# Modulated attention, product-key routing layer, and two mixer and feed-forward layers

A Trainium2 kernel in Tile, and a series of changes to it. Each change is traced through the code, then its result is given.

The kernel forms twelve 512-column modulation blocks with `mod_mm`, spread between its first projections and attention, which adds eight matmuls over four 32-partition groups and writes `modT`. It normalises and transposes the input and context rows into `xT`, modulates them into a high and a low float32r part, and projects them with three matmuls per product (`mm3`) into PSUM tiles of `pacc`. Differential and grouped attention follow, then a routed layer over 128 x 128 keys, then `NL` layers of attention, spectral mixing and a gated feed-forward. TensorE writes the PSUM tiles of `pacc` and `pps` (four slots each), ScalarE and VectorE empty them, and DMA queues stream weights into `raw`, which `split` divides into `whi` and `wlo`. Tile places the semaphores from its record of reads and writes, and a tile waits for a slot of its tag until all users of an earlier tile are done.

## The inputs

The reference program's inputs, by name, type and shape:

~~~text
x: float32 [1, 256, 1024]
c: float32 [1, 1024]
ctx: float32 [1, 256, 1024]
c_ctx: float32 [1024]
w_mod: float32 [1, 1024, 6144]
b_mod: float32 [1, 6144]
norm1_g: float32 [1, 1024]
norm2_g: float32 [1, 1024]
w_in: float32 [1, 1024, 2304]
w_out: float32 [1, 1024, 1024]
diff_lq1: float32 [1, 64]
diff_lk1: float32 [1, 64]
diff_lq2: float32 [1, 64]
diff_lk2: float32 [1, 64]
diff_subln_g: float32 [1, 128]
gqa_q_norm_g: float32 [1, 64]
gqa_k_norm_g: float32 [1, 64]
peer_wq: float32 [1, 1024, 2048]
peer_subkeys: float32 [1, 8, 2, 128, 128]
peer_u: float32 [1, 16384, 1024]
peer_v: float32 [1, 16384, 1024]
final_norm_g: float32 [1024]
norm1_2: float32 [2, 1024]
w_in_2: float32 [2, 1024, 1280]
w_fourier_2: float32 [2, 512, 512]
b_fourier_2: float32 [2, 512]
q_norm_2: float32 [2, 64]
k_norm_2: float32 [2, 64]
sink_2: float32 [2, 8]
g_fourier_out_2: float32 [2, 512]
g_attn_out_2: float32 [2, 512]
w_o_2: float32 [2, 1024, 1024]
norm2_2: float32 [2, 1024]
w_up_2: float32 [2, 1024, 5632]
conv_w_2: float32 [2, 3, 5632]
conv_b_2: float32 [2, 5632]
w_down_2: float32 [2, 2816, 1024]
~~~

## The kernel

This version passes the check below. Parts that the changes do not touch are left out, as marked.

~~~python
import math
from contextlib import ExitStack
import concourse.bass as bass
import concourse.tile as tile
from concourse import mybir
from concourse._compat import with_exitstack
F32 = mybir.dt.float32
F32R = mybir.dt.float32r
BF16 = mybir.dt.bfloat16
U32 = mybir.dt.uint32
AF = mybir.ActivationFunctionType
OP = mybir.AluOpType
AX = mybir.AxisListType
PSUM = bass.MemoryType.PSUM
D = 1024
T = 256
NL = 2
NFT = 22
EPS = 1e-6
PRIO = 100
NEG = -3.0e38
MASK = -(2.0 ** 127)
COLS = {}
_o = 0
for _n, _w in (("cc", 16), ("norm1_g", 8), ("bmod", 48), ("norm2_g", 8), ("subln", 1), ("norm1_2", 16), ("norm2_2", 16),
               ("gfo", 8), ("gao", 8), ("conv_w", NL * 44 * 3), ("conv_b", NL * 44)):
    COLS[_n] = (_o, _w)
    _o += _w
NCOLS = _o
ROWS = {}
_o = 0
for _n, _w in (("gqn", 64), ("gkn", 64), ("lq1", 64), ("lk1", 64), ("lq2", 64), ("lk2", 64),
               ("qn2", 128), ("kn2", 128), ("sink", 16)):
    ROWS[_n] = (_o, _w)
    _o += _w
NROWS = _o
CONST = {}
_o = 0
for _n, _w in (("ident", 128), ("iota", 128), ("rope_a_c", 128), ("rope_a_s", 128), ("rope_b_c", 128),
               ("rope_b_s", 128), ("mask", 256)):
    CONST[_n] = (_o, _w)
    _o += _w
NCONST = _o
@with_exitstack
def tile_kernel(ctx: ExitStack, tc: tile.TileContext, x_in, ctx_in, cols_in, rows_in, fin_in, bf_in, const_in,
                dft_in, w_mod, w_in, w_out, wq, skT_in, u_in, v_in, wu2, wqkv2, wf2, wo2, wup2, wdn2, out, dbg=None):
    nc = tc.nc
    dbg = dbg or {}
    ve, sc, te, gp, sy = nc.vector, nc.scalar, nc.tensor, nc.gpsimd, nc.sync
    cp = ctx.enter_context(tc.tile_pool(name="cp", bufs=1))
    sm = ctx.enter_context(tc.tile_pool(name="sm", bufs=4))
    dp = ctx.enter_context(tc.tile_pool(name="dp", bufs=1, space=bass.MemoryType.DRAM))
    RW = "tile"
    pacc = ctx.enter_context(tc.tile_pool(name="pacc", bufs=4, space=PSUM))
    pps = ctx.enter_context(tc.tile_pool(name="pps", bufs=4, space=PSUM))
    def dump(name, ap):
        if name in dbg:
            sy.dma_start(dbg[name], ap)
    cols = cp.tile([128, NCOLS], F32, name="cols")
    cst = cp.tile([128, NCONST], F32, name="cst")
    x_dram = dp.tile([128, 2, D], F32, name="x_dram")
    sy.dma_start(cols[:, 0:72], cols_in[:, 0:72])
    sy.dma_start(cst[:, 0:128], const_in[:, 0:128])
    def col(n, i=0, w=1):
        o, _ = COLS[n]
        return cols[:, o + i:o + i + w]
    def con(n):
        o, w = CONST[n]
        return cst[:, o:o + w]
    ident = con("ident")
    halfneg = cp.tile([128, 16], F32, name="halfneg")
    ve.memset(halfneg, -0.5)
    junk = cp.tile([128, 512], BF16, name="junk")
    cur = {}
    def streams(pool, nraw, nsplit):
        cur["pool"], cur["raw"], cur["split"] = pool, nraw, nsplit
    def load_raw(src, shape=None, tag="raw", bufs=None, q=None):
        raw = cur["pool"].tile([128, 1024], F32, name="raw", tag=tag, bufs=bufs or cur["raw"])
        dst = raw if shape is None else raw.rearrange("p (a b) -> p a b", a=shape)
        (q or sy).dma_start(dst, src)
        return raw
    def split(raw):
        hi = cur["pool"].tile([128, 1024], F32R, name="whi", bufs=cur["split"])
        lo = cur["pool"].tile([128, 1024], F32R, name="wlo", bufs=cur["split"])
        with tc.high_priority(PRIO):
            sc.activation(hi, raw, AF.Copy)
            ve.tensor_tensor(lo, raw, hi.bitcast(F32), op=OP.subtract)
        return hi, lo
    def load_w(src, shape=None):
        return split(load_raw(src, shape))
    def mm3(ps, whi, wlo, mhi, mlo, start, stop):
        te.matmul(ps, whi, mhi, start=start, stop=False)
        te.matmul(ps, whi, mlo, start=False, stop=False)
        te.matmul(ps, wlo, mhi, start=False, stop=stop)
    def rows_acc(accs, kts, weights, shi, slo, tail=2):
        last = len(kts) - 1
        def part(i, wt, t):
            hi, lo = wt
            for n in range(2):
                mm3(accs[t, n], shi(kts[i], t), slo(kts[i], t), hi[:, n * 512:(n + 1) * 512],
                    lo[:, n * 512:(n + 1) * 512], i == 0, i == last)
# ... lines 102 to 109 left out
    def new_accs():
        return {(t, n): pacc.tile([128, 512], F32, name="acc") for t in range(2) for n in range(2)}
    def rstd_of(ss, n, width):
        ms = sm.tile([128, 16], F32, name="ms")
        r = sm.tile([128, 16], F32, name="rs")
        ve.tensor_scalar(ms[:, :n], ss, 1.0 / width, EPS, op0=OP.mult, op1=OP.add)
        gp.tensor_tensor(r[:, :n], ms[:, :n], halfneg[:, :n], op=OP.pow)
        return r[:, :n]
    def chunk_sq(ss4, x3, t, n):
        sc.activation(junk, x3[:, t, n * 512:(n + 1) * 512], AF.Square, scale=1.0 / 32.0,
                      accum_out=ss4[:, 2 * t + n:2 * t + n + 1])
    def new_ss():
        return sm.tile([128, 4], F32, name="ss4")
    def rstd_halves(ss4):
        ms = sm.tile([128, 16], F32, name="ms")
        r = sm.tile([128, 16], F32, name="rs")
        ve.scalar_tensor_tensor(ms[:, 0:2], ss4[:, 0:4:2], EPS, ss4[:, 1:4:2], op0=OP.add, op1=OP.add)
        gp.tensor_tensor(r[:, :2], ms[:, :2], halfneg[:, :2], op=OP.pow)
        return r[:, :2]
    def diags(r, n):
        dg = sm.tile([128, 4, 128], F32, name="dg", bufs=1)
        for i in range(n):
            ve.tensor_scalar(dg[:, i, :], ident, r[:, i:i + 1], None, op0=OP.mult)
        return dg
    def transpose_split(pool, src, nb, dhi, dlo, scale, shift=None, diag=None):
        for b0 in range(0, nb, 2):
            ps = pps.tile([128, 2, T], F32, name="ps")
# ... lines 137 to 143 left out
            if shift is not None:
                hf = pool.tile([128, 2, T], F32, name="hf", bufs=2)
# ... lines 146 to 164 left out
    def scale_rows(dst, src, r, off, n):
        for c in range(off, off + n, 512):
            ve.tensor_scalar(dst[:, 0, c:c + 512], src[:, 0, c:c + 512], r[:, 0:1], None, op0=OP.mult)
            sc.activation(dst[:, 1, c:c + 512], src[:, 1, c:c + 512], AF.Copy, scale=r[:, 1:2])
    def norm_T(xn, x3, r, dhi, dlo, pool, scale, shift=None):
        scale_rows(xn, x3, r, 0, D)
        transpose_split(pool, lambda t, b: xn[:, t, b * 128:(b + 1) * 128], 8, dhi, dlo, scale, shift)
    def rope(pool, dst, src, tabc, tabs, H, a, half):
        s4 = src.rearrange("p (h a z i) -> p h a z i", h=H, a=a, z=2)
        t2 = pool.tile([128, 512], F32, name="rt2", bufs=1)[:, :H * 64]
        t1 = pool.tile([128, 512], F32, name="rt1", bufs=1)[:, :H * 64]
        t24 = t2.rearrange("p (h a z i) -> p h a z i", h=H, a=a, z=2)
        tb = tabs.rearrange("p (a z i) -> p a z i", a=a, z=2)
        ve.tensor_tensor(t1.rearrange("p (h d) -> p h d", h=H), src.rearrange("p (h d) -> p h d", h=H),
                         tabc.unsqueeze(1).to_broadcast([128, H, 64]), op=OP.mult)
        for z in range(2):
            for ai in range(a):
                ve.tensor_tensor(t24[:, :, ai, z, :], s4[:, :, ai, 1 - z, :],
                                 tb[:, ai, z, :].unsqueeze(1).to_broadcast([128, H, half]), op=OP.mult)
        t13 = t1.rearrange("p (h d) -> p h d", h=H)
        t23 = t2.rearrange("p (h d) -> p h d", h=H)
        ve.tensor_tensor(dst, t13, t23, op=OP.add)
    def gain_tab(pool, gain, tc_, ts_, a, half, name):
        c = pool.tile([128, 2, 64], F32, name=name + "c")
        s = pool.tile([128, 2, 64], F32, name=name + "s")
        ve.tensor_tensor(c, tc_.rearrange("p (t d) -> p t d", t=2), gain.unsqueeze(1).to_broadcast([128, 2, 64]), op=OP.mult)
        for ai in range(a):
            for z in range(2):
                o = (ai * 2 + z) * half
                g = (ai * 2 + 1 - z) * half
                ve.tensor_tensor(s[:, :, o:o + half], ts_.rearrange("p (t d) -> p t d", t=2)[:, :, o:o + half],
                                 gain[:, g:g + half].unsqueeze(1).to_broadcast([128, 2, half]), op=OP.mult)
        return c, s
    def head_rstd(pool, src, H):
        sq = pool.tile([128, 512], F32, name="sq", bufs=1)[:, :H * 64]
        sc.activation(sq, src, AF.Square)
        hs = sm.tile([128, 16], F32, name="hs")
        ve.tensor_reduce(hs[:, :H], sq.rearrange("p (h d) -> p h d", h=H), axis=AX.X, op=OP.add)
        return rstd_of(hs[:, :H], H, 64)
    def scale_heads(dst, src, r, H):
        ve.tensor_tensor(dst, src, r.unsqueeze(2).to_broadcast([128, H, 64]), op=OP.mult)
    def bcast_cols(dst, colap):
        for hh in range(2):
            ps = pps.tile([128, 4, 128], F32, name="ps")
            for b in range(4):
                te.matmul(ps[:, b, :], colap(hh * 4 + b).to_broadcast([128, 128]), ident, start=True, stop=True)
            sc.activation(dst[:, hh * 512:(hh + 1) * 512], ps, AF.Copy)
    modT = cp.tile([128, 48, 2], F32, name="modT")
    a2 = cp.tile([128, 8], F32, name="a2")
    p2s = ExitStack()
    p2 = p2s.enter_context(tc.tile_pool(name="p2", bufs=1, side="right", reuse_waits=RW))
    x1s = ExitStack()
    x_sb = x1s.enter_context(tc.tile_pool(name="x1p", bufs=1, side="right", reuse_waits=RW)).tile([128, 2, D], F32, name="x_sb")
    with ExitStack() as b1:
        streams(b1.enter_context(tc.tile_pool(name="st1", bufs=1)), 3, 2)
        p1 = b1.enter_context(tc.tile_pool(name="p1", bufs=1))
        p1w = b1.enter_context(tc.tile_pool(name="p1w", bufs=2))
        sT = p1.tile([128, 8, 32], F32, name="sT")
        gp.memset(sT, 0.0)
        sc.activation(sT[:, :, 0:2], col("cc", 0, 16).rearrange("p (k r) -> p k r", r=2), AF.Silu)
        mraw = {}
        def mod_load(n, pool, bufs, q):
            mraw[n] = []
            for j in range(4):
                raw = pool.tile([128, 2, 512], F32, name="mraw", bufs=bufs)
                q.dma_start(raw, w_mod[j * 256:(j + 1) * 256, n * 512:(n + 1) * 512].rearrange("(k p) f -> p k f", p=128))
                mraw[n].append(raw)
        def mod_mm(n):
            ps = pps.tile([128, 512], F32, name="ps")
            for kt in range(8):
                g = kt % 4
                te.matmul(ps[32 * g:32 * g + 32, :], sT[:, kt, :], mraw[n][kt // 2][:, kt % 2, :],
                          start=(kt < 4), stop=(kt >= 4))
            del mraw[n]
            mr = p1w.tile([128, 512], F32, name="mr", bufs=1)
            sc.activation(mr, ps, AF.Copy)
            ps2 = pps.tile([128, 4, 4, 32], F32, name="ps")
            for b in range(4):
                te.transpose(ps2[:, b], mr[:, b * 128:(b + 1) * 128], ident)
            m2 = sm.tile([128, 4, 2], F32, name="m2")
            ve.tensor_reduce(m2, ps2[:, :, :, 0:2].rearrange("p b g r -> p b r g"), axis=AX.X, op=OP.add)
            ve.tensor_tensor(modT[:, n * 4:(n + 1) * 4, :], m2,
                             col("bmod", n * 4, 4).unsqueeze(2).to_broadcast([128, 4, 2]), op=OP.add)
        rows = p1.tile([128, NROWS], F32, name="rows")
        def row(n):
            o, w = ROWS[n]
            return rows[:, o:o + w]
        hhi = p1.tile([128, 8, 2 * T], F32R, name="hhi")
        hlo = p1.tile([128, 8, 2 * T], F32R, name="hlo")
        acol = p1.tile([128, 8, 2], F32, name="acol")
        def project_part(accs, c0, width, js, between=None):
            kk = 1024 // width
            for j in js:
                hi, lo = load_w(w_in[j * kk * 128:(j + 1) * kk * 128, c0:c0 + width].rearrange("(k p) f -> p k f", p=128), kk)
                for t in accs:
                    for k in range(kk):
                        kt = j * kk + k
                        mm3(accs[t][:, :width], hhi[:, kt, t * 128:(t + 1) * 128], hlo[:, kt, t * 128:(t + 1) * 128],
                            hi[:, k * width:(k + 1) * width], lo[:, k * width:(k + 1) * width], kt == 0, kt == 7)
        def project(c0, width, tiles, mod=None):
            accs = {t: pacc.tile([128, 512], F32, name="acc") for t in tiles}
            n = width // 128
            project_part(accs, c0, width, range(n // 2))
            if mod is not None:
                mod_next(mod)
            project_part(accs, c0, width, range(n // 2, n))
            return accs
        def modulate(b0):
            ve.scalar_tensor_tensor(acol[:, b0:b0 + 4, :], modT[:, 8 + b0:12 + b0, :], 1.0,
                                    col("norm1_g", b0, 4).unsqueeze(2).to_broadcast([128, 4, 2]), op0=OP.add, op1=OP.mult)
            for r in range(2):
                for b in range(b0, b0 + 4):
                    z = xT[:, b, r * T:(r + 1) * T]
                    h = hhi[:, b, r * T:(r + 1) * T]
                    if b % 2 == 0:
                        ve.tensor_scalar(z, z, acol[:, b, r:r + 1], modT[:, b, r:r + 1], op0=OP.mult, op1=OP.add)
                    else:
                        sc.activation(z, z, AF.Identity, scale=acol[:, b, r:r + 1], bias=modT[:, b, r:r + 1])
                    sc.activation(h, z, AF.Copy)
                    ve.tensor_tensor(hlo[:, b, r * T:(r + 1) * T], z, h.bitcast(F32), op=OP.subtract)
        with tc.tile_pool(name="nt", bufs=1, reuse_waits=RW) as nt:
            c_sb = p2.tile([128, 2, D], F32, name="c_sb", tag="h2hi")
            sy.dma_start(x_sb, x_in.rearrange("(t p) d -> p t d", p=128))
            mod_load(2, nt, 8, sy)
            mod_load(0, nt, 8, sy)
            sy.dma_start(c_sb, ctx_in.rearrange("(t p) d -> p t d", p=128))
            xT = nt.tile([128, 8, 2 * T], F32, name="xT")
            for r, src in ((0, x_sb), (1, c_sb)):
# ... lines 293 to 297 left out
                for b0 in range(0, 8, 2):
                    ps = pps.tile([128, 2, T], F32, name="ps")
                    for b in range(2):
                        for t in range(2):
                            te.matmul(ps[:, b, t * 128:(t + 1) * 128], src[:, t, (b0 + b) * 128:(b0 + b + 1) * 128],
                                      dg[:, t, :], start=True, stop=True)
                    sc.activation(xT[:, b0:b0 + 2, r * T:(r + 1) * T], ps, AF.Copy)
                if r == 0:
                    mod_mm(2)
                    mod_mm(0)
            modulate(0)
            dk = {t: pacc.tile([128, 512], F32, name="acc") for t in range(4)}
            project_part(dk, 512, 512, (0, 1))
            mod_load(3, nt, 8, sy)
            mod_load(1, nt, 8, sy)
            mod_mm(3)
            mod_mm(1)
            modulate(4)
            sy.dma_start(rows, rows_in.partition_broadcast(128))
            sy.dma_start(cst[:, 128:], const_in[:, 128:])
            sy.dma_start(cols[:, 72:], cols_in[:, 72:])
            project_part(dk, 512, 512, (2, 3))
        dump("hhi", hhi.bitcast(F32))
        p1b = b1.enter_context(tc.tile_pool(name="p1b", bufs=1, reuse_waits=RW))
        lw = p1.tile([128, 64], F32, name="lw")
        lsum = p1.tile([128, 2], F32, name="lsum")
        lam = p1.tile([128, 1], F32, name="lam")
        for i, (a, b) in enumerate((("lq1", "lk1"), ("lq2", "lk2"))):
            ve.tensor_tensor(lw, row(a), row(b), op=OP.mult)
            ve.tensor_reduce(lsum[:, i:i + 1], lw, axis=AX.X, op=OP.add)
        sc.activation(lsum, lsum, AF.Exp)
        ve.tensor_scalar(lam, lsum[:, 0:1], lsum[:, 1:2], 0.8 - 0.6 * math.exp(0.0), op0=OP.subtract, op1=OP.add)
        gqc, gqs = gain_tab(p1, row("gqn"), con("rope_a_c"), con("rope_a_s"), 2, 16, "gq")
        gkc, gks = gain_tab(p1, row("gkn"), con("rope_a_c"), con("rope_a_s"), 2, 16, "gk")
        rac = con("rope_a_c").rearrange("p (t d) -> p t d", t=2)
        ras = con("rope_a_s").rearrange("p (t d) -> p t d", t=2)
        qz = p1b.tile([128, 4, 2, T], F32, name="qz")
        kT = p1b.tile([128, 4, 2 * T], F32, name="kT")
        gqz = p1b.tile([128, 4, 2, T], F32, name="gqz")
        gkT = p1b.tile([128, 2 * T], F32, name="gkT")
        vv = p1b.tile([128, 4, 512], F32, name="vv")
        gv = p1b.tile([128, 4, 128], F32, name="gv")
# ... lines 340 to 342 left out
        def key_slot(t):
            return t + 2 if t < 2 else t - 2
        st1 = cur["pool"]
        mod_load(4, st1, 4, sy)
        def mod_next(n):
            mod_mm(n)
            if n < 11:
                mod_load(n + 1, st1, 4, gp)
        mod_next(4)
        for t in range(4):
            raw = p1w.tile([128, 512], F32, name="praw")
            sc.activation(raw, dk[t], AF.Copy)
            if t < 2:
                q = p1w.tile([128, 8, 64], F32, name="prot")
                rope(p1w, q, raw, rac[:, t, :], ras[:, t, :], 8, 2, 16)
                qf = q.rearrange("p h d -> p (h d)")
            else:
                qf = raw
            ps = pps.tile([128, 4, 128], F32, name="ps")
# ... lines 362 to 365 left out
        accs = project(0, 512, (0, 1), 5)
        for t in range(2):
            raw = p1w.tile([128, 512], F32, name="praw")
            sc.activation(raw, accs[t], AF.Copy)
            q = p1w.tile([128, 8, 64], F32, name="prot")
            rope(p1w, q, raw, rac[:, t, :], ras[:, t, :], 8, 2, 16)
            ps = pps.tile([128, 4, 128], F32, name="ps")
            qf = q.rearrange("p h d -> p (h d)")
            for h in range(4):
                te.transpose(ps[:, h, :], qf[:, h * 128:(h + 1) * 128], ident)
            ve.tensor_scalar(qz[0:64, :, 0, t * 128:(t + 1) * 128], ps[0:64], 0.125, None, op0=OP.mult)
            sc.activation(qz[64:128, :, 1, t * 128:(t + 1) * 128], ps[64:128], AF.Copy, scale=0.125)
        mod_next(6)
        accs = project(1024, 512, (0, 1, 2, 3), 7)
        for t in range(4):
            sc.activation(vv[:, key_slot(t), :], accs[t], AF.Copy)
        mod_next(8)
        accs = project(1536, 512, (0, 1))
        for t in range(2):
            raw = p1w.tile([128, 512], F32, name="praw")
            sc.activation(raw, accs[t], AF.Copy)
            r = head_rstd(p1w, raw, 8)
            q = p1w.tile([128, 8, 64], F32, name="prot")
            rope(p1w, q, raw, gqc[:, t, :], gqs[:, t, :], 8, 2, 16)
            q2 = p1w.tile([128, 4, 2, 64], F32, name="prot2")
            ve.tensor_tensor(q2.rearrange("p j w d -> p w j d"), q.rearrange("p (w j) d -> p w j d", w=2),
                             r.rearrange("p (w j) -> p w j", w=2).unsqueeze(3).to_broadcast([128, 2, 4, 64]), op=OP.mult)
            ps = pps.tile([128, 4, 128], F32, name="ps")
            for j in range(4):
                te.transpose(ps[:, j, :], q2[:, j].rearrange("p w d -> p (w d)"), ident)
            ve.tensor_scalar(gqz[0:64, :, 0, t * 128:(t + 1) * 128], ps[0:64], 0.125, None, op0=OP.mult)
            sc.activation(gqz[64:128, :, 1, t * 128:(t + 1) * 128], ps[64:128], AF.Copy, scale=0.125)
        mod_next(9)
        accs = project(2048, 256, (0, 1, 2, 3))
        psk = pps.tile([128, 4, 128], F32, name="ps")
        for t in range(4):
            raw = p1w.tile([128, 128], F32, name="pkraw")
            sc.activation(raw, accs[t][:, 0:128], AF.Copy)
            ve.tensor_copy(gv[:, key_slot(t), :], accs[t][:, 128:256])
            r = head_rstd(p1w, raw, 2)
            k1 = p1w.tile([128, 2, 64], F32, name="pk1")
            if t < 2:
                rope(p1w, k1, raw, gkc[:, t, :], gks[:, t, :], 2, 2, 16)
            else:
                ve.tensor_tensor(k1, raw.rearrange("p (h d) -> p h d", h=2),
                                 row("gkn").unsqueeze(1).to_broadcast([128, 2, 64]), op=OP.mult)
            k2 = p1w.tile([128, 2, 64], F32, name="pk2")
            scale_heads(k2, k1, r, 2)
            te.transpose(psk[:, key_slot(t), :], k2.rearrange("p h d -> p (h d)"), ident)
        sc.activation(gkT, psk.rearrange("p a b -> p (a b)"), AF.Copy)
        mod_next(10)
# ... lines 417 to 421 left out
        o_cat = p2.tile([128, 2, D], F32, name="o_cat", tag="h2hi")
        pa = b1.enter_context(tc.tile_pool(name="pa", bufs=2))
        def softmax_p(lhsT, rhs, name):
            ps = pps.tile([128, 512], F32, name="ps")
            te.matmul(ps, lhsT, rhs, start=True, stop=True)
            m = sm.tile([128, 1], F32, name="mx")
            ve.tensor_reduce(m, ps, axis=AX.X, op=OP.max, negate=True)
            p = pa.tile([128, 512], F32, name=name, bufs=4)
            s = sm.tile([128, 1], F32, name="sm")
            sc.activation(p, ps, AF.Exp, bias=m, accum_out=s)
            r = sm.tile([128, 1], F32, name="rc", bufs=16)
            ve.reciprocal(r, s)
            return p, r
        def p_transpose(p, i):
            ps = pacc.tile([128, 4, 128], F32, name="acc")
            for k in range(4):
                te.transpose(ps[:, k, :], p[:, k * 128:(k + 1) * 128], ident)
            pt = pa.tile([128, 4, 128], F32, name="pt", bufs=3)
            if i % 2:
                sc.activation(pt, ps, AF.Copy)
            else:
                ve.tensor_copy(pt, ps)
            return pt
        for t in range(2):
            od = pacc.tile([128, 4, 128], F32, name="acc")
            for h in range(4):
                pr = [softmax_p(qz[:, h, i, t * 128:(t + 1) * 128], kT[:, h, :], "pp") for i in range(2)]
                c2 = sm.tile([128, 1], F32, name="c2")
                ve.tensor_tensor(c2, pr[1][1], lam, op=OP.mult)
                pn = pr[1][0]
                ve.tensor_scalar(pn, pn, c2, None, op0=OP.mult)
                pd = pa.tile([128, 512], F32, name="pd")
                ve.scalar_tensor_tensor(pd, pr[0][0], pr[0][1], pn, op0=OP.mult, op1=OP.subtract)
                pt = p_transpose(pd, h)
                for k in range(4):
                    te.matmul(od[:, h, :], pt[:, k, :], vv[:, k, h * 128:(h + 1) * 128], start=(k == 0), stop=(k == 3))
            of = pa.tile([128, 4, 128], F32, name="of", bufs=1)
            sc.activation(of, od, AF.Copy)
            hs = sm.tile([128, 16], F32, name="hs")
            for h in range(4):
                sc.activation(junk[:, 0:128], od[:, h, :], AF.Square, accum_out=hs[:, h:h + 1])
            r = rstd_of(hs[:, :4], 4, 128)
            ve.tensor_tensor(o_cat[:, t, 0:512].rearrange("p (h d) -> p h d", h=4), of,
                             r.unsqueeze(2).to_broadcast([128, 4, 128]), op=OP.mult)
        mod_next(11)
        for t in range(2):
            for w in range(2):
                og = pacc.tile([128, 4, 128], F32, name="acc")
                rr = sm.tile([128, 4], F32, name="rr")
# ... lines 471 to 476 left out
                ve.tensor_tensor(o_cat[:, t, 512 + w * 256:768 + w * 256].rearrange("p (j d) -> p j d", j=4),
                                 og[:, :, w * 64:(w + 1) * 64], rr.unsqueeze(2).to_broadcast([128, 4, 64]), op=OP.mult)
        dump("o_cat", o_cat)
        ve.scalar_tensor_tensor(a2, modT[:, 32:40, 0], 1.0, col("norm2_g", 0, 8), op0=OP.add, op1=OP.mult)
        s08 = p1.tile([128, 1], F32, name="s08")
        ve.tensor_scalar(s08, col("subln"), 1.0 - (0.8 - 0.6 * math.exp(0.0)), None, op0=OP.mult)
        oh = hhi[:, :, 0:T]
        ol = hlo[:, :, 0:T]
        transpose_split(pa, lambda t, b: o_cat[:, t, b * 128:(b + 1) * 128], 8, hhi, hlo,
                        lambda b: s08 if b < 4 else None)
        ss_x = new_ss()
        g1b = p1b.tile([128, D], F32, name="g1b", tag="qz")
# ... lines 489 to 492 left out
        for t in range(2):
            for n in range(2):
                tmp = pa.tile([128, 512], F32, name="gtmp")
# ... lines 496 to 500 left out
    IA = 88
    sy.dma_start(x_dram, x_sb)
    with ExitStack() as b2:
        streams(b2.enter_context(tc.tile_pool(name="st2", bufs=1, reuse_waits=RW)), 3, 3)
        pA = b2.enter_context(tc.tile_pool(name="pA", bufs=1, reuse_waits=RW))
        A0 = pA.tile([128, IA, T], F32, name="A0")
        idx = p2.tile([128, 3, T], F32, name="idx")
        h2hi = p2.tile([128, 8, T], F32R, name="h2hi")
        h2lo = p2.tile([128, 8, T], F32R, name="h2lo")
        with tc.tile_pool(name="nt2", bufs=1, reuse_waits=RW) as nt:
            xn = nt.tile([128, 2, D], F32, name="xn")
# ... lines 512 to 514 left out
        pr = rt.enter_context(tc.tile_pool(name="pr", bufs=1, reuse_waits=RW))
        qp = pr.tile([128, 16, T], F32, name="qp")
        def wstat(src, mhi, mlo, ps):
            hi, lo = load_w(src)
            for k in range(8):
                mm3(ps, hi[:, k * 128:(k + 1) * 128], lo[:, k * 128:(k + 1) * 128], mhi[:, k, :], mlo[:, k, :], k == 0, k == 7)
        def wstat_first(srcs, mhi, mlo, ps):
            wts = [load_w(a_) for a_ in srcs]
            for k0 in range(0, 8, 2):
                for (hi, lo), o in zip(wts, ps):
                    for k in (k0, k0 + 1):
                        mm3(o, hi[:, k * 128:(k + 1) * 128], lo[:, k * 128:(k + 1) * 128], mhi[:, k, :], mlo[:, k, :], k == 0, k == 7)
        qps = {}
        for g in range(3):
            qps[g] = pacc.tile([128, T], F32, name="acc")
        wstat_first([wq[g] for g in range(3)], h2hi, h2lo, [qps[g] for g in range(3)])
        for g in range(16):
            if g >= 3:
                qps[g] = pacc.tile([128, T], F32, name="acc")
                wstat(wq[g], h2hi, h2lo, qps[g])
            sc.activation(qp[:, g, :], qps[g], AF.Copy)
        skT = pr.tile([128, 16, 128], F32, name="skT")
        sy.dma_start(skT, skT_in)
        iota16 = con("iota")[:, 0:16]
        def routing():
            for t in range(2):
                s = pr.tile([128, 16, 128], F32, name="s")
                for g in range(4):
                    ps = pps.tile([128, 4, 128], F32, name="ps")
# ... lines 544 to 547 left out
                sv = pr.tile([128, 16, 16], F32, name="sv")
                si = pr.tile([128, 16, 16], U32, name="si")
# ... lines 550 to 564 left out
                sif = pr.tile([128, 8, 2, 16], F32, name="sif")
                ve.tensor_copy(sif.rearrange("p h z k -> p (h z k)"), si.rearrange("p h k -> p (h k)"))
                yield 0.4
                cand = pr.tile([128, 8, 16, 16], F32, name="cand")
# ... lines 569 to 574 left out
                bv = pr.tile([128, 8, 16], F32, name="bv")
                bp = pr.tile([128, 8, 16], U32, name="bp")
# ... lines 577 to 591 left out
                w = pr.tile([128, 8, 16], F32, name="w")
                ve.tensor_tensor(w, bv, bv[:, :, 0:1].to_broadcast([128, 8, 16]), op=OP.subtract)
                sc.activation(w, w, AF.Exp)
                ws = sm.tile([128, 8], F32, name="ws")
# ... lines 596 to 599 left out
                pos = pr.tile([128, 2, 128], U32, name="pos")
# ... lines 601 to 603 left out
                posf = pr.tile([128, 2, 128], F32, name="posf")
                ve.tensor_copy(posf, pos)
                yield 0.6
                ij = pr.tile([128, 2, 128], F32, name="ij")
# ... lines 608 to 619 left out
                ps = pps.tile([128, 4, 128], F32, name="ps")
# ... lines 621 to 627 left out
        def Asl(i0, i1, t0, t1):
            if i1 <= IA:
                return [(A0[:, i0:i1, t0:t1], 0, i1 - i0)]
            if i0 >= IA:
                return [(state["A1"][:, i0 - IA:i1 - IA, t0:t1], 0, i1 - i0)]
            return [(A0[:, i0:IA, t0:t1], 0, IA - i0), (state["A1"][:, 0:i1 - IA, t0:t1], IA - i0, i1 - i0)]
        po = []
        def gbuild():
            iota = con("iota")
            for g in range(T // 4):
                ts = slice(4 * g, 4 * g + 4)
                J = po[0].tile([128, 4, 128], F32, name="J")
                I = po[0].tile([128, 4, 128], F32, name="I")
# ... lines 641 to 645 left out
                ps = pps.tile([128, 4, 128], F32, name="ps")
# ... lines 647 to 658 left out
        def bg():
            yield from routing()
            rt.close()
            pA1 = ph2.enter_context(tc.tile_pool(name="pA1", bufs=1, reuse_waits=RW))
            state["A1"] = pA1.tile([128, 128 - IA, T], F32, name="A1")
            po.append(ph3.enter_context(tc.tile_pool(name="po", bufs=2, reuse_waits=RW)))
            yield from gbuild()
# ... lines 666 to 669 left out
        RATE = 2.85
        alive = True
        for p in range(64):
# ... lines 673 to 675 left out
            ps = pacc.tile([128, 2, T], F32, name="acc")
# ... lines 677 to 699 left out
        x_sb = ctx.enter_context(tc.tile_pool(name="x2p", bufs=1, side="right", reuse_waits=RW)).tile([128, 2, D], F32, name="x_sb2")
        sy.dma_start(x_sb, x_dram)
        with tc.tile_pool(name="p3", bufs=2, side="right", reuse_waits=RW) as p3:
            fin = p3.tile([128, D], F32, name="fin", bufs=1)
            gp.dma_start(fin, fin_in.partition_broadcast(128))
            gb = p3.tile([128, D], F32, name="g2b", bufs=1)
# ... lines 706 to 708 left out
            def w_split(i):
                p, k = divmod(i, 2)
                if p not in wsp:
                    (wt, _, _), = Asl(2 * p, 2 * p + 2, 0, T)
                    whi = p3.tile([128, 2, T], F32R, name="gwhi")
                    wlo = p3.tile([128, 2, T], F32R, name="gwlo")
                    sc.activation(whi, wt, AF.Copy)
                    ve.tensor_tensor(wlo, wt, whi.bitcast(F32), op=OP.subtract)
                    wsp.clear()
                    wsp[p] = (whi, wlo)
                return wsp[p][0][:, k], wsp[p][1][:, k]
# ... lines 720 to 723 left out
            for t in range(2):
                for n in range(2):
                    tmp = p3.tile([128, 512], F32, name="gtmp")
# ... lines 727 to 733 left out
            rfin = sm.tile([128, 2], F32, name="rfin", bufs=1)
            r = rstd_halves(ss_x)
            ve.tensor_copy(rfin, r)
            r2 = sm.tile([128, 2], F32, name="r2")
            rx = sm.tile([128, 2], F32, name="rx")
# ... lines 739 to 745 left out
    with ExitStack() as b3:
        pb = b3.enter_context(tc.tile_pool(name="pb", bufs=1, reuse_waits=RW))
        st3 = b3.enter_context(tc.tile_pool(name="st3", bufs=1, reuse_waits=RW))
        streams(st3, 3, 2)
        rows = pb.tile([128, NROWS], F32, name="rows2")
        gp.dma_start(rows, rows_in.partition_broadcast(128))
        bfb = pb.tile([128, NL * 512], F32, name="bfb")
        gp.dma_start(bfb, bf_in.partition_broadcast(128))
        def row2(n, i, w):
            o, _ = ROWS[n]
            return rows[:, o + i:o + i + w]
        mhi = pb.tile([128, 4, 512], F32R, name="mhi")
        mlo = pb.tile([128, 4, 512], F32R, name="mlo")
        chi = pb.tile([128, 3, 2, 256], F32R, name="chi")
        clo = pb.tile([128, 3, 2, 256], F32R, name="clo")
# ... lines 761 to 777 left out
        qz = pb.tile([128, 4, 2, T], F32, name="qz2")
        gp.memset(qz[0:64, :, 1, :], 0.0)
        gp.memset(qz[64:128, :, 0, :], 0.0)
        identr = pb.tile([128, 128], F32R, name="identr")
        maskr = pb.tile([128, 2, 128], F32R, name="maskr")
        sc.activation(identr, ident, AF.Copy)
        sc.activation(maskr, con("mask").rearrange("p (t k) -> p t k", t=2), AF.Copy)
        for l in range(NL):
            pat = ExitStack()
            pw = pat.enter_context(tc.tile_pool(name=f"pw{l}", bufs=2, side="right", reuse_waits=RW))
            hhi = pb.tile([128, 8, T], F32R, name="hhi", tag="h3hi")
            hlo = pb.tile([128, 8, T], F32R, name="hlo", tag="h3lo")
            if l:
                rx = rstd_halves(ss_x)
            xn = pb.tile([128, 2, D], F32, name="xn", tag="big")
# ... lines 793 to 800 left out
            y_cat = pb.tile([128, 2, D], F32, name="y_cat", tag="big")
            qc, qs = gain_tab(pw, row2("qn2", l * 64, 64), con("rope_b_c"), con("rope_b_s"), 1, 32, "q2")
            kc, ks_ = gain_tab(pw, row2("kn2", l * 64, 64), con("rope_b_c"), con("rope_b_s"), 1, 32, "k2")
            def project2(c0, width):
                kk = 1024 // width
                accs = [pacc.tile([128, 512], F32, name="acc") for t in range(2)]
                for j in range(8 // kk):
                    hi, lo = load_w(wqkv2[l, j * kk * 128:(j + 1) * kk * 128, c0:c0 + width].rearrange("(k p) f -> p k f", p=128), kk)
                    for t in range(2):
                        for k in range(kk):
                            kt = j * kk + k
                            mm3(accs[t][:, :width], hhi[:, kt, t * 128:(t + 1) * 128], hlo[:, kt, t * 128:(t + 1) * 128],
                                hi[:, k * width:(k + 1) * width], lo[:, k * width:(k + 1) * width], kt == 0, kt == 7)
                return accs
            accs = project2(512, 256)
            kT2 = pb.tile([128, T], F32, name="kT2")
            v2 = pb.tile([128, 2, 128], F32, name="v2")
            psk = pps.tile([128, 4, 128], F32, name="ps")
            for t in range(2):
                raw = pw.tile([128, 128], F32, name="pkraw")
# ... lines 821 to 823 left out
                k1 = pw.tile([128, 2, 64], F32, name="pk1")
                rope(pw, k1, raw, kc[:, t, :], ks_[:, t, :], 2, 1, 32)
                k2 = pw.tile([128, 2, 64], F32, name="pk2")
# ... lines 827 to 830 left out
            for t in range(2):
                raw = pw.tile([128, 512], F32, name="praw")
                sc.activation(raw, accs[t], AF.Copy)
                r = head_rstd(pw, raw, 8)
                q = pw.tile([128, 8, 64], F32, name="prot")
                rope(pw, q, raw, qc[:, t, :], qs[:, t, :], 8, 1, 32)
                q2 = pw.tile([128, 4, 2, 64], F32, name="prot2")
                ve.tensor_tensor(q2.rearrange("p j w d -> p w j d"), q.rearrange("p (w j) d -> p w j d", w=2),
                                 r.rearrange("p (w j) -> p w j", w=2).unsqueeze(3).to_broadcast([128, 2, 4, 64]), op=OP.mult)
                ps = pps.tile([128, 4, 128], F32, name="ps")
# ... lines 841 to 845 left out
            nsnk = sm.tile([128, 8], F32, name="nsnk", bufs=1)
            ve.tensor_scalar(nsnk, snk, -1.0, None, op0=OP.mult)
            def split_ps(ps, h, lw_):
                sc.activation(h, ps, AF.Copy)
                ve.tensor_tensor(lw_, ps, h.bitcast(F32), op=OP.subtract)
            def scores(t):
                p = pw.tile([128, 4, 2, T], F32, name="smk")
                nm = sm.tile([128, 4, 2], F32, name="nm")
                s8 = sm.tile([128, 4, 2], F32, name="s8")
                jw = lambda z: z.rearrange("p (w j) -> p j w", w=2)
                for j in range(4):
                    ps = pps.tile([128, 2, T], F32, name="ps")
# ... lines 858 to 866 left out
                es = sm.tile([128, 4, 2], F32, name="es")
# ... lines 868 to 872 left out
            def values(t, p, s8):
                ogs = [pacc.tile([128, 4, 128], F32, name="acc") for w in range(2)]
                for j in range(4):
                    ps = pps.tile([128, 2, 2, 128], F32, name="ps")
# ... lines 877 to 879 left out
                    pt = pw.tile([128, 2, 2, 128], F32, name="pt", bufs=3)
# ... lines 881 to 890 left out
            def mix_part(z):
                ss = sm.tile([128, 2], F32, name="ssm")
                for t in range(2):
                    sc.activation(junk, y_cat[:, t, z * 512:(z + 1) * 512], AF.Square, accum_out=ss[:, t:t + 1])
                scale_rows(y_cat, y_cat, rstd_of(ss, 2, 512), z * 512, 512)
                gain = col("gao" if z else "gfo", l * 4, 4)
                transpose_split(pw, lambda t, b: y_cat[:, t, (4 * z + b) * 128:(4 * z + b + 1) * 128], 4,
                                hmhi[:, 4 * z:4 * z + 4, :], hmlo[:, 4 * z:4 * z + 4, :],
                                lambda b: gain[:, b:b + 1])
            uhi = pb.tile([128, 4, T], F32R, name="uhi", tag="ufhi")
            ulo = pb.tile([128, 4, T], F32R, name="ulo", tag="uflo")
            for g in range(2):
                ps = pacc.tile([128, 2, T], F32, name="acc")
# ... lines 904 to 909 left out
            rhi = pb.tile([128, 2, 640], F32R, name="rhi")
            rlo = pb.tile([128, 2, 640], F32R, name="rlo")
            for s in range(2):
                ps = pacc.tile([128, 512], F32, name="acc")
                for k in range(4):
                    mm3(ps, uhi[:, k, s * 128:(s + 1) * 128], ulo[:, k, s * 128:(s + 1) * 128], mhi[:, k, :], mlo[:, k, :], k == 0, k == 3)
                rf = pw.tile([128, 640], F32, name="rf")
# ... lines 917 to 924 left out
            fhi = pb.tile([128, 4, T], F32R, name="fhi", tag="ufhi")
            flo = pb.tile([128, 4, T], F32R, name="flo", tag="uflo")
            plan = (((0, 0), (256, 2)), ((128, 0), (384, 2)), ((512, 0), (256, 1)), ((128, 0), (384, 1)))
            for g in range(2):
                ps = pacc.tile([128, 2, T], F32, name="acc")
# ... lines 930 to 938 left out
            hmhi = pb.tile([128, 8, T], F32R, name="hmhi", tag="h3hi")
            hmlo = pb.tile([128, 8, T], F32R, name="hmlo", tag="h3lo")
            mix_part(1)
            accs = [pacc.tile([128, 512], F32, name="acc") for t in range(2)]
# ... lines 943 to 953 left out
            def add_x(accs):
                ss = new_ss()
                for t in range(2):
                    for n in range(2):
                        xs = x_sb[:, t, n * 512:(n + 1) * 512]
                        ve.tensor_tensor(xs, accs[t, n], xs, op=OP.add)
                        chunk_sq(ss, x_sb, t, n)
                return ss
# ... lines 962 to 966 left out
            hhi = pb.tile([128, 8, T], F32R, name="hhi", tag="h3hi")
            hlo = pb.tile([128, 8, T], F32R, name="hlo", tag="h3lo")
            xn = pb.tile([128, 2, D], F32, name="xn", tag="big")
            norm_T(xn, x_sb, rstd_halves(ss_x), hhi, hlo, pb, lambda b: col("norm2_2", l * 8 + b))
            pat.close()
            accs = {(t, n): pacc.tile([128, 512], F32, name="acc") for t in range(2) for n in range(2)}
            pff = pat.enter_context(tc.tile_pool(name=f"pff{l}", bufs=3, side="right", reuse_waits=RW))
# ... lines 974 to 979 left out
            def ld(n):
                if n < len(seq):
                    z, f = seq[n]
                    raws[n] = load_raw(wup2[l, f + z * NFT] if z < 2 else wdn2[l, f * 128:(f + 1) * 128, :])
            def sp(n):
                if n < len(seq):
                    wts[n] = split(raws.pop(n))
            with tc.manual_schedule():
# ... lines 988 to 991 left out
                ups = {n: pps.tile([128, T], F32, name="ps") for n in range(3)}
# ... lines 993 to 998 left out
                for n, (z, f) in enumerate(seq):
# ... lines 1000 to 1002 left out
                    while late:
                        lf, y = late.pop()
                        ghi = pff.tile([128, T], F32R, name="ghi")
                        glo = pff.tile([128, T], F32R, name="glo")
# ... lines 1007 to 1017 left out
                    ps = ups.pop(n) if n in ups else pps.tile([128, T], F32, name="ps")
# ... lines 1019 to 1021 left out
                    y = pff.tile([128, T], F32, name=f"cy{z}")
# ... lines 1023 to 1040 left out
    def put(n, a):
        o, w = CONST[n]
        c[:, o:o + w] = a.reshape(128, w)
    put("ident", np.eye(128, dtype=np.float32))
    put("iota", np.broadcast_to(np.arange(128, dtype=np.float32), (128, 128)))
    def rope_tab(angs):
        cc, ss = [], []
        for a in angs:
            cc += [np.cos(a), np.cos(a)]
            ss += [-np.sin(a), np.sin(a)]
        f = lambda z: np.concatenate(z, 1).astype(np.float32).reshape(2, 128, 64).transpose(1, 0, 2)
        return f(cc), f(ss)
# ... lines 1053 to 1101 left out
def kernel(**inputs):
# ... lines 1103 to 1108 left out
    for name, a in pack(inputs).items():
        arrays[f"in_{name}_dram"] = a
        args.append(nc.dram_tensor(f"in_{name}_dram", a.shape, mybir.dt.from_np(a.dtype), kind="ExternalInput").ap())
    args.append(nc.dram_tensor("out_0_dram", (T, D), F32, kind="ExternalOutput").ap())
# ... lines 1113 to 1117 left out
~~~

## The check

Each version is built for the chip and then run in the instruction-level simulator with its race detector on. The run must end, and the outputs must be finite and agree with the reference within bounds. A version can fail by a data race (a PSUM bank conflict among them), a semaphore race, a deadlock, NaN or inf, wrong values, a read of memory that it has not written, or a refusal by the build. The simulator fills memory that was never written with NaN and refuses most reads of bytes that still belong to an earlier tile. Tile gives a tile its slot at its first write; tiles of one tag take their slots in the order in which the code first writes them, while other ready work may be reordered; a deadlock over slots is found when the kernel is built.

## Change 1, to the kernel above

~~~diff
--- before.py
+++ after.py
@@ -230,7 +230,7 @@
                 q.dma_start(raw, w_mod[j * 256:(j + 1) * 256, n * 512:(n + 1) * 512].rearrange("(k p) f -> p k f", p=128))
                 mraw[n].append(raw)
         def mod_mm(n):
-            ps = pps.tile([128, 512], F32, name="ps")
+            ps = pacc.tile([128, 512], F32, name="acc")
             for kt in range(8):
                 g = kt % 4
                 te.matmul(ps[32 * g:32 * g + 32, :], sT[:, kt, :], mraw[n][kt // 2][:, kt % 2, :],
~~~

The change makes `mod_mm` accumulate its modulation product in a `pacc` tile under the `acc` name instead of a `pps` tile under `ps`. Two things are to be checked: whether every `project` call that passes `mod` leaves `mod_mm` an `acc` slot it can obtain, and whether `pacc` can give a slot to `mod_mm(3)` and `mod_mm(1)` between the two `project_part` calls on `dk`.

`pacc` has `bufs=4`. `project(0, 512, (0, 1), 5)` holds two `acc` tiles, so `mod_mm(5)` takes a third. `project(1024, 512, (0, 1, 2, 3), 7)` holds all four when `mod_mm(7)` asks for a fifth. Its second half writes tiles that already have slots and takes its weights through `raw`, `whi` and `wlo`, which `mod_mm` does not use, so it can go ahead, and the copies into `vv` then free a slot. No circle closes there.

`dk` is four `acc` tiles, first written by `project_part(dk, 512, 512, (0, 1))`, so 4 of 4 slots are held when `mod_mm(3)` first writes its `ps`. The last reader of `dk` is `sc.activation(raw, dk[t], AF.Copy)`, after `project_part(dk, 512, 512, (2, 3))`.

Those matmuls read `hhi` blocks 4 to 7, written by `modulate(4)`, which needs `modT[:, 12:16]` from `mod_mm(3)`. So `mod_mm(3)` waits for a slot of `dk`, `dk` waits for `modulate(4)`, and `modulate(4)` waits for `mod_mm(3)`: the build meets a deadlock.

Verdict: it deadlocks.

Result: the version deadlocked.

~~~text
DeadlockException: Deadlock detected!
Tile acc_340 (needed by I-341, InstMatmult from kernel.py::236) is waiting for a slot of tag 'acc' (without tag= or offset=, a tile's tag is its name) of pool 'pacc' (bufs=4); all of that tag's slots are held by acc_260, acc_261, acc_262, acc_263.
Tile mraw_530 (needed by I-531, InstDMACopy from kernel.py::230) is waiting for a slot of tag 'mraw' (without tag= or offset=, a tile's tag is its name) of pool 'st1' (bufs=4); all of that tag's slots are held by mraw_503, mraw_505, mraw_507, mraw_509.
Tile whi_592 (needed by I-594, InstActivation from kernel.py::86) is waiting for a slot of tag 'whi' (without tag= or offset=, a tile's tag is its name) of pool 'st1' (bufs=2); all of that tag's slots are held by whi_408, whi_438.
[cut]
~~~

## Change 2, to the kernel above

This one passes the check and is taken as given; a later change starts from it.

~~~diff
--- before.py
+++ after.py
@@ -236,7 +236,7 @@
                 te.matmul(ps[32 * g:32 * g + 32, :], sT[:, kt, :], mraw[n][kt // 2][:, kt % 2, :],
                           start=(kt < 4), stop=(kt >= 4))
             del mraw[n]
-            mr = p1w.tile([128, 512], F32, name="mr", bufs=1)
+            mr = p1.tile([128, 512], F32, name="mr")
             sc.activation(mr, ps, AF.Copy)
             ps2 = pps.tile([128, 4, 4, 32], F32, name="ps")
             for b in range(4):
@@ -252,15 +252,20 @@
         hhi = p1.tile([128, 8, 2 * T], F32R, name="hhi")
         hlo = p1.tile([128, 8, 2 * T], F32R, name="hlo")
         acol = p1.tile([128, 8, 2], F32, name="acol")
-        def project_part(accs, c0, width, js, between=None):
+        def project_w(c0, width, j):
             kk = 1024 // width
+            return load_w(w_in[j * kk * 128:(j + 1) * kk * 128, c0:c0 + width].rearrange("(k p) f -> p k f", p=128), kk)
+        def project_mm(accs, ts, width, j, wt):
+            kk = 1024 // width
+            hi, lo = wt
+            for t in ts:
+                for k in range(kk):
+                    kt = j * kk + k
+                    mm3(accs[t][:, :width], hhi[:, kt, t * 128:(t + 1) * 128], hlo[:, kt, t * 128:(t + 1) * 128],
+                        hi[:, k * width:(k + 1) * width], lo[:, k * width:(k + 1) * width], kt == 0, kt == 7)
+        def project_part(accs, c0, width, js):
             for j in js:
-                hi, lo = load_w(w_in[j * kk * 128:(j + 1) * kk * 128, c0:c0 + width].rearrange("(k p) f -> p k f", p=128), kk)
-                for t in accs:
-                    for k in range(kk):
-                        kt = j * kk + k
-                        mm3(accs[t][:, :width], hhi[:, kt, t * 128:(t + 1) * 128], hlo[:, kt, t * 128:(t + 1) * 128],
-                            hi[:, k * width:(k + 1) * width], lo[:, k * width:(k + 1) * width], kt == 0, kt == 7)
+                project_mm(accs, accs, width, j, project_w(c0, width, j))
         def project(c0, width, tiles, mod=None):
             accs = {t: pacc.tile([128, 512], F32, name="acc") for t in tiles}
             n = width // 128
~~~

## Change 3, on top of change 2

~~~diff
--- before.py
+++ after.py
@@ -236,7 +236,7 @@
                 te.matmul(ps[32 * g:32 * g + 32, :], sT[:, kt, :], mraw[n][kt // 2][:, kt % 2, :],
                           start=(kt < 4), stop=(kt >= 4))
             del mraw[n]
-            mr = p1.tile([128, 512], F32, name="mr")
+            mr = p1w.tile([128, 512], F32, name="mr", bufs=1)
             sc.activation(mr, ps, AF.Copy)
             ps2 = pps.tile([128, 4, 4, 32], F32, name="ps")
             for b in range(4):
@@ -274,19 +274,19 @@
                 mod_next(mod)
             project_part(accs, c0, width, range(n // 2, n))
             return accs
-        def modulate(b0):
-            ve.scalar_tensor_tensor(acol[:, b0:b0 + 4, :], modT[:, 8 + b0:12 + b0, :], 1.0,
-                                    col("norm1_g", b0, 4).unsqueeze(2).to_broadcast([128, 4, 2]), op0=OP.add, op1=OP.mult)
-            for r in range(2):
-                for b in range(b0, b0 + 4):
-                    z = xT[:, b, r * T:(r + 1) * T]
-                    h = hhi[:, b, r * T:(r + 1) * T]
-                    if b % 2 == 0:
-                        ve.tensor_scalar(z, z, acol[:, b, r:r + 1], modT[:, b, r:r + 1], op0=OP.mult, op1=OP.add)
-                    else:
-                        sc.activation(z, z, AF.Identity, scale=acol[:, b, r:r + 1], bias=modT[:, b, r:r + 1])
-                    sc.activation(h, z, AF.Copy)
-                    ve.tensor_tensor(hlo[:, b, r * T:(r + 1) * T], z, h.bitcast(F32), op=OP.subtract)
+        def modulate(b0, r):
+            if r == 0:
+                ve.scalar_tensor_tensor(acol[:, b0:b0 + 4, :], modT[:, 8 + b0:12 + b0, :], 1.0,
+                                        col("norm1_g", b0, 4).unsqueeze(2).to_broadcast([128, 4, 2]), op0=OP.add, op1=OP.mult)
+            for b in range(b0, b0 + 4):
+                z = xT[:, b, r * T:(r + 1) * T]
+                h = hhi[:, b, r * T:(r + 1) * T]
+                if b % 2 == 0:
+                    ve.tensor_scalar(z, z, acol[:, b, r:r + 1], modT[:, b, r:r + 1], op0=OP.mult, op1=OP.add)
+                else:
+                    sc.activation(z, z, AF.Identity, scale=acol[:, b, r:r + 1], bias=modT[:, b, r:r + 1])
+                sc.activation(h, z, AF.Copy)
+                ve.tensor_tensor(hlo[:, b, r * T:(r + 1) * T], z, h.bitcast(F32), op=OP.subtract)
         with tc.tile_pool(name="nt", bufs=1, reuse_waits=RW) as nt:
             c_sb = p2.tile([128, 2, D], F32, name="c_sb", tag="h2hi")
             sy.dma_start(x_sb, x_in.rearrange("(t p) d -> p t d", p=128))
@@ -307,21 +307,29 @@
                             te.matmul(ps[:, b, t * 128:(t + 1) * 128], src[:, t, (b0 + b) * 128:(b0 + b + 1) * 128],
                                       dg[:, t, :], start=True, stop=True)
                     sc.activation(xT[:, b0:b0 + 2, r * T:(r + 1) * T], ps, AF.Copy)
+                    if r == 0 and b0 == 2:
+                        mod_mm(2)
                 if r == 0:
-                    mod_mm(2)
                     mod_mm(0)
-            modulate(0)
+                    modulate(0, 0)
+            modulate(0, 1)
             dk = {t: pacc.tile([128, 512], F32, name="acc") for t in range(4)}
-            project_part(dk, 512, 512, (0, 1))
+            dq = {t: pps.tile([128, 512], F32, name="ps") for t in range(2)}
+            wdk = [project_w(512, 512, j) for j in range(2)]
             mod_load(3, nt, 8, sy)
             mod_load(1, nt, 8, sy)
-            mod_mm(3)
-            mod_mm(1)
-            modulate(4)
+            for ts in ((0, 1), (2, 3)):
+                for j in range(2):
+                    project_mm(dk, ts, 512, j, wdk[j])
+                    if ts[0]:
+                        mod_mm((3, 1)[j])
+            modulate(4, 0)
+            modulate(4, 1)
+            project_part(dq, 0, 512, (0, 1))
+            project_part(dk, 512, 512, (2, 3))
             sy.dma_start(rows, rows_in.partition_broadcast(128))
             sy.dma_start(cst[:, 128:], const_in[:, 128:])
             sy.dma_start(cols[:, 72:], cols_in[:, 72:])
-            project_part(dk, 512, 512, (2, 3))
         dump("hhi", hhi.bitcast(F32))
         p1b = b1.enter_context(tc.tile_pool(name="p1b", bufs=1, reuse_waits=RW))
         lw = p1.tile([128, 64], F32, name="lw")
@@ -368,10 +376,11 @@
                 te.transpose(ps[:, h, :], qf[:, h * 128:(h + 1) * 128], ident)
             ks = key_slot(t)
             sc.activation(kT[:, :, ks * 128:(ks + 1) * 128], ps, AF.Copy)
-        accs = project(0, 512, (0, 1), 5)
+        project_part(dq, 0, 512, (2, 3))
+        mod_next(5)
         for t in range(2):
             raw = p1w.tile([128, 512], F32, name="praw")
-            sc.activation(raw, accs[t], AF.Copy)
+            sc.activation(raw, dq[t], AF.Copy)
             q = p1w.tile([128, 8, 64], F32, name="prot")
             rope(p1w, q, raw, rac[:, t, :], ras[:, t, :], 8, 2, 16)
             ps = pps.tile([128, 4, 128], F32, name="ps")
@@ -380,11 +389,10 @@
                 te.transpose(ps[:, h, :], qf[:, h * 128:(h + 1) * 128], ident)
             ve.tensor_scalar(qz[0:64, :, 0, t * 128:(t + 1) * 128], ps[0:64], 0.125, None, op0=OP.mult)
             sc.activation(qz[64:128, :, 1, t * 128:(t + 1) * 128], ps[64:128], AF.Copy, scale=0.125)
-        mod_next(6)
-        accs = project(1024, 512, (0, 1, 2, 3), 7)
+        accs = project(1024, 512, (0, 1, 2, 3), 6)
         for t in range(4):
             sc.activation(vv[:, key_slot(t), :], accs[t], AF.Copy)
-        mod_next(8)
+        mod_next(7)
         accs = project(1536, 512, (0, 1))
         for t in range(2):
             raw = p1w.tile([128, 512], F32, name="praw")
@@ -400,7 +408,7 @@
                 te.transpose(ps[:, j, :], q2[:, j].rearrange("p w d -> p (w d)"), ident)
             ve.tensor_scalar(gqz[0:64, :, 0, t * 128:(t + 1) * 128], ps[0:64], 0.125, None, op0=OP.mult)
             sc.activation(gqz[64:128, :, 1, t * 128:(t + 1) * 128], ps[64:128], AF.Copy, scale=0.125)
-        mod_next(9)
+        mod_next(8)
         accs = project(2048, 256, (0, 1, 2, 3))
         psk = pps.tile([128, 4, 128], F32, name="ps")
         for t in range(4):
@@ -418,7 +426,6 @@
             scale_heads(k2, k1, r, 2)
             te.transpose(psk[:, key_slot(t), :], k2.rearrange("p h d -> p (h d)"), ident)
         sc.activation(gkT, psk.rearrange("p a b -> p (a b)"), AF.Copy)
-        mod_next(10)
         dump("qz", qz)
         dump("kT", kT)
         dump("gqz", gqz)
@@ -465,6 +472,7 @@
             hs = sm.tile([128, 16], F32, name="hs")
             for h in range(4):
                 sc.activation(junk[:, 0:128], od[:, h, :], AF.Square, accum_out=hs[:, h:h + 1])
+            mod_next(9 + t)
             r = rstd_of(hs[:, :4], 4, 128)
             ve.tensor_tensor(o_cat[:, t, 0:512].rearrange("p (h d) -> p h d", h=4), of,
                              r.unsqueeze(2).to_broadcast([128, 4, 128]), op=OP.mult)
~~~

The change returns `mr` to `p1w`, splits `modulate` by `r`, starts the first query projection early in `dq` from `pps`, and moves several `mod_mm` and `mod_next` calls. Two things are to be checked: whether `pps` has enough slots for every `ps` tile written while `dq` is held, and whether each `modT` block is written before `modulate` and later readers use it.

`dq` takes two of the four `pps` slots at its first write, in `project_part(dq, 0, 512, (0, 1))`, after `mod_mm(3)` and `mod_mm(1)`. Until `sc.activation(raw, dq[t], AF.Copy)`, two slots remain. `mod_mm(4)` and `mod_mm(5)` use `ps` and `ps2`, and the transposes of each key tile use one. The copies into `mr` and `kT` and the reduce into `m2` empty them, and none of these waits for `dq`, so two suffice. `wdk` holds two `whi` and two `wlo`, exactly the split count, and the next `project_w` follows its last use. `dk` and `dq` tiles fill a bank each and see `kt` 0 to 7 in order.

`modulate(0, 0)` reads `modT` 8:12 and 0:4, written by `mod_mm(2)` and `mod_mm(0)` in the `r == 0` pass, and makes `acol` for both `r`. `modulate(4, 0)` reads 12:16 and 4:8, written by `mod_mm((3, 1)[j])` when `ts` is `(2, 3)`. Blocks 4 to 11 then each run once, in order, after their loads, and all precede the read of `modT[:, 32:40, 0]` for `a2`.

Verdict: it passes the check.

Result: the version passed the check.

## Change 4, to the kernel above

~~~diff
--- before.py
+++ after.py
@@ -22,8 +22,8 @@
 MASK = -(2.0 ** 127)
 COLS = {}
 _o = 0
-for _n, _w in (("cc", 16), ("norm1_g", 8), ("bmod", 48), ("norm2_g", 8), ("subln", 1), ("norm1_2", 16), ("norm2_2", 16),
-               ("gfo", 8), ("gao", 8), ("conv_w", NL * 44 * 3), ("conv_b", NL * 44)):
+for _n, _w in (("norm1_g", 8), ("norm2_g", 8), ("bmod", 48), ("subln", 1), ("norm1_2", 16), ("norm2_2", 16),
+               ("gfo", 8), ("gao", 8), ("conv_w", NL * 44 * 3), ("conv_b", NL * 44), ("cc", 16)):
     COLS[_n] = (_o, _w)
     _o += _w
 NCOLS = _o
~~~

The change reorders the column table `COLS`, moving `cc` from the first position to the last and `norm2_g` ahead of `bmod`. Two things are to be checked: whether every column read before the load of `cols[:, 72:]`, including `cc` for the Silu into `sT`, lies in `cols[:, 0:72]`, and whether the host fills `cols_in` by the same offsets that `col` uses.

The new widths put `norm1_g` at 0:8, `norm2_g` at 8:16, `bmod` at 16:64 and `subln` at 64:65. After `norm1_2`, `norm2_2`, `gfo`, `gao`, `conv_w` (264) and `conv_b` (88), `cc` begins at 465 and ends at 481. The opening load fills `cols[:, 0:72]`, which covers `norm1_g` and `bmod`. The Silu into `sT[:, :, 0:2]` reads `col("cc", 0, 16)`, that is `cols[:, 465:481]`. The line that writes those columns, `sy.dma_start(cols[:, 72:], cols_in[:, 72:])`, stands far below, after `modulate(4)`.

Tile keeps the order of the code for one range of bytes, so that later load is held behind the Silu's read, and the Silu reads 16 columns that have never been written. Every block of `modT` is formed from `sT`, so all of them would take in those values.

The widths still add up to 481 and `col` takes its offset from the same `COLS`. The host's filling of `cols_in` cannot matter here, because its columns 465:481 have not been loaded when they are read.

Verdict: it reads memory that it has not written, or goes out of bounds.

Result: the version read memory that it had not written, or went out of bounds.

~~~text
RuntimeError: Attempt to read data for sbuf tensor cols_69 (id: 6) accessed memory that's uninitialized
~~~

## Change 5, to the kernel above

~~~diff
--- before.py
+++ after.py
@@ -41,6 +41,8 @@
     CONST[_n] = (_o, _w)
     _o += _w
 NCONST = _o
+class K:
+    pass
 @with_exitstack
 def tile_kernel(ctx: ExitStack, tc: tile.TileContext, x_in, ctx_in, cols_in, rows_in, fin_in, bf_in, const_in,
                 dft_in, w_mod, w_in, w_out, wq, skT_in, u_in, v_in, wu2, wqkv2, wf2, wo2, wup2, wdn2, out, dbg=None):
@@ -59,8 +61,8 @@
     cols = cp.tile([128, NCOLS], F32, name="cols")
     cst = cp.tile([128, NCONST], F32, name="cst")
     x_dram = dp.tile([128, 2, D], F32, name="x_dram")
-    sy.dma_start(cols[:, 0:72], cols_in[:, 0:72])
-    sy.dma_start(cst[:, 0:128], const_in[:, 0:128])
+    sy.dma_start(cols, cols_in)
+    sy.dma_start(cst, const_in)
     def col(n, i=0, w=1):
         o, _ = COLS[n]
         return cols[:, o + i:o + i + w]
~~~

The change adds an empty class `K` and makes the two opening loads fetch all of `cols` and `cst`, while the later loads of `cols[:, 72:]` and `cst[:, 128:]` remain. Two things are to be checked: whether those later loads are ordered against the opening loads and all readers of the same bytes, and whether they write the values that the opening loads put there.

The opening loads now write all of `cols` (481 columns) and `cst` (1024), and the later ones write `cols[:, 72:]` and `cst[:, 128:]` again, all from `sy`. The Trainium skill ("DMA: Bandwidth & Descriptors") states that two DMAs on one queue are not ordered in their writes and that only the completion semaphore orders them. Tile tracks the write after write on each tile and supplies that wait. Of the readers in between, `cc`, `norm1_g` and `bmod` end at column 72 and `ident` at 128, outside the rewritten ranges. Readers such as `con("rope_a_c")` at 256:384 and `col("norm2_g", 0, 8)` at 72:80 come after the second load in the code and wait for it.

The later loads copy `cols_in[:, 72:]` and `const_in[:, 128:]` into the same column numbers, and the sources are `ExternalInput` tensors. Column `c` therefore receives column `c` of the same input both times, and the rewrite leaves equal values. The empty class `K` issues no instruction.

Verdict: it passes the check.

Result: the version passed the check.
